# A change to a kernel

A Trainium2 kernel in raw Bass. Each change is traced through the code before it is run; then its result is given, and at the end why.

## The inputs

From the reference program:

~~~python
D_MODEL = 1024
BATCH = 1
SEQ = 512
DEPTH = 2
DEC_BATCH = 8
DEC_SEQ = 8
PAST_LEN = 4096
PAGE_SIZE = 128
N_MIXERS = 2
N_A_LAYERS = (DEPTH + 1) // 2
N_B_LAYERS = DEPTH // 2
CHUNK = 128
D_GMLP = 3 * D_MODEL
G_A = 8
GW_A = D_GMLP // G_A
D_RNN = D_MODEL
H_B = 8
BW_B = D_RNN // H_B
CONV_W = 4
LRU_C = 8.0
D_FF = ((8 * D_MODEL + 3 * 256 - 1) // (3 * 256)) * 256
EPS = 1e-6
kernel_name = "hybrid_gmlp_rglru_decode_step"
_drawn_inputs = setup_inputs
def setup_inputs(seed: int = 0) -> dict:
    key = jax.random.key(seed)
    ks = jax.random.split(key, 24)
    f32 = jnp.float32
    nrm = lambda k, shape, scale: jax.random.normal(k, shape, f32) * scale
    u = jax.random.uniform(ks[20], (N_B_LAYERS, D_RNN), f32, 0.9, 0.999)
    s = u ** (1.0 / LRU_C)
    return {
        "x_prompt": nrm(ks[0], (BATCH, SEQ, D_MODEL), 1.0),
        "x_sample": nrm(ks[1], (DEC_BATCH, DEC_SEQ, D_MODEL), 1.0),
        "state_conv": nrm(ks[2], (N_B_LAYERS, DEC_BATCH, CONV_W - 1, D_RNN), 1.0),
        "state_h": nrm(ks[3], (N_B_LAYERS, DEC_BATCH, D_RNN), 1.0),
        "norm_gains": 1.0 + nrm(ks[4], (DEPTH, 4, D_MODEL), 0.02),
        "gm_w_in": nrm(ks[5], (N_A_LAYERS, D_MODEL, 2 * D_GMLP), D_MODEL ** -0.5),
        "gm_b_in": nrm(ks[6], (N_A_LAYERS, 2 * D_GMLP), 0.02),
        "gm_ln_g": 1.0 + nrm(ks[7], (N_A_LAYERS, D_GMLP), 0.02),
        "gm_ln_b": nrm(ks[8], (N_A_LAYERS, D_GMLP), 0.02),
        "gm_w_s": nrm(ks[9], (N_A_LAYERS, G_A, CHUNK, CHUNK), CHUNK ** -0.5),
        "gm_b_s": 1.0 + nrm(ks[10], (N_A_LAYERS, G_A, CHUNK), 0.02),
        "gm_w_out": nrm(ks[11], (N_A_LAYERS, D_GMLP, D_MODEL), D_GMLP ** -0.5),
        "rg_w_in": nrm(ks[12], (N_B_LAYERS, D_MODEL, 2 * D_RNN), D_MODEL ** -0.5),
        "rg_conv_w": nrm(ks[13], (N_B_LAYERS, CONV_W, D_RNN), CONV_W ** -0.5),
        "rg_conv_b": nrm(ks[14], (N_B_LAYERS, D_RNN), 0.02),
        "rg_w_a": nrm(ks[15], (N_B_LAYERS, H_B, BW_B, BW_B), BW_B ** -0.5),
        "rg_b_a": nrm(ks[16], (N_B_LAYERS, H_B, BW_B), 0.02),
        "rg_w_x": nrm(ks[17], (N_B_LAYERS, H_B, BW_B, BW_B), BW_B ** -0.5),
        "rg_b_x": nrm(ks[18], (N_B_LAYERS, H_B, BW_B), 0.02),
        "rg_lambda": jnp.log(s) - jnp.log1p(-s),
        "rg_w_out": nrm(ks[19], (N_B_LAYERS, D_RNN, D_MODEL), D_RNN ** -0.5),
        "ffn_w_in": nrm(ks[21], (DEPTH, D_MODEL, 2 * D_FF), D_MODEL ** -0.5),
        "ffn_w_out": nrm(ks[22], (DEPTH, D_FF, D_MODEL), D_FF ** -0.5),
    }
def setup_inputs(seed=0):
    import zlib
    import numpy as np
    out = dict(_drawn_inputs(seed))
    spreads = {}
    factors = {'gm_ln_g': 2.826, 'gm_ln_b': 2.882, 'gm_b_s': 3.103, 'rg_b_a': 8.0, 'rg_b_x': 7.645}
    for name, (base, spread) in spreads.items():
        noise = np.random.default_rng([zlib.crc32(name.encode()), seed]).standard_normal(out[name].shape)
        drawn = base * np.exp(spread * noise) if base else spread * noise
        out[name] = __import__('jax').numpy.asarray(drawn.astype(out[name].dtype))
    for name, factor in factors.items():
        out[name] = (out[name] * factor).astype(out[name].dtype)
    return out
~~~

## The kernel

This version passes the check below. Parts that the changes do not touch are left out, as marked.

~~~python
from contextlib import ExitStack
import concourse.bass as bass
from concourse import mybir
F32 = mybir.dt.float32
F32R = mybir.dt.float32r
ALU = mybir.AluOpType
ACT = mybir.ActivationFunctionType
P = 128
EPS = 1e-6
BANK = 512
def plan(D, DG, DFF):
    counts = [("V", DG // 384 * 4), ("U", DG // P), ("GO", 2 * (DG // 256)), ("FI0", 2 * DFF // P),
              ("FO0", 2 * 12), ("RI", 2 * D // P), ("RO", 2 * (D // 256)), ("FI1", 2 * DFF // P),
              ("FO1", 2 * 12)]
    base, slots = {}, []
    for name, n in counts:
        base[name] = len(slots)
# ... lines 18 to 21 left out
def trunk_kernel(nc, x_prompt, x_sample, state_conv, state_h, norm_gains,
# ... lines 23 to 26 left out
    _, T, D = x_prompt.shape
    NB, NS, _ = x_sample.shape
    TS = NB * NS
    TT = T + TS
    HT = TT // 2
    KD = D // P
    DG = gm_w_out.shape[1]
    DFF = ffn_w_out.shape[1]
    GRP = gm_w_s.shape[1]
    GW = DG // GRP
    FG = GW // P
    KF = DFF // P
    CW = rg_conv_w.shape[1]
    NC = T // P
    NT = NC + 1
    assert TS == 64 and D == 1024 and GW == 384 and KF == 22 and CW == 4
# ... lines 43 to 48 stand in the diff
        def sb(name, shape, dt=F32):
            return ctx.enter_context(nc.sbuf_tensor(name, shape, dt))
        def sem(name):
            return ctx.enter_context(nc.semaphore(name))
        xT = sb("xT", [P, KD, TT])
        hh = sb("hh", [P, KD, TT], F32R)
        hl = sb("hl", [P, KD, TT], F32R)
# ... lines 56 to 60 left out
        whi = sb("whi", [P, 4, 1024], F32R)
        wlo = sb("wlo", [P, 4, 1024], F32R)
        acc = sb("acc", [P, NT * P])
        tmp = sb("tmp", [P, 3, TT])
        rb = sb("rb", [P, TT])
        par = sb("par", [P, 152])
        hist = sb("hist", [P, KD, 32])
        ident = sb("ident", [P, P])
        ones = sb("ones", [P, P])
# ... lines 70 to 73 left out
        stats = sb("stats", [P, NT, GRP, 6])
        mv = sb("mv", [P, NT, 2])
        lnr = sb("lnr", [P, NT])
# ... lines 77 to 92 stand in the diff
            return ap2.unsqueeze(2).to_broadcast([ap2.shape[0], ap2.shape[1], n])
        def halves(ap2):
            return ap2.rearrange("p (h n) -> p h n", h=2)
        def pair(m, lo=0, hi=HT):
# ... lines 97 to 99 left out
        def yt(k):
            return yb[:, bass.ds(k * TT, TT)]
# ... lines 102 to 104 left out
        xin = [wide[0:(P if c < NC else TS), c * D:(c + 1) * D] for c in range(NT)]
# ... lines 106 to 123 left out
        def xbt(h):
            return wide[:, h * XB:h * XB + TT]
        def xc(h):
            return wide[:, XC0 + h * TT:XC0 + (h + 1) * TT]
# ... lines 128 to 131 left out
        def gain(layer, i, k):
            c = (layer * 4 + i) * KD + k
            return par[:, c:c + 1]
# ... lines 135 to 137 left out
        lo_ready = sem("weights_lo_ready")
        unit_done = sem("unit_done")
        pair_free = [sem(f"pair_free{m}") for m in range(4)]
        h_pair_used = sem("h_pair_used")
        a_hi = sem("wide_hi_ready")
        a_lo = sem("wide_lo_ready")
        h_hi = sem("h_hi_ready")
        h_lo = sem("h_lo_ready")
# ... lines 146 to 151 stand in the diff
        lnrow_landed = [sem("lnrow_landed0"), sem("lnrow_landed1")]
        v_stored = [sem("v_stored0"), sem("v_stored1")]
# ... lines 154 to 158 left out
        x_turned, x_ready = sem("x_turned"), sem("x_ready")
        ws_masked, ws_turned, ws_ready = sem("ws_masked"), sem("ws_turned"), sem("ws_ready")
        sq_ready, sq_added = sem("squares_ready"), sem("squares_added")
        tok_done, std_ready, diag_ready = sem("tok_done"), sem("std_ready"), sem("diag_ready")
        rtok_ready = sem("rtok_ready")
        bc_done, rb_ready = sem("bc_done"), sem("rb_ready")
        v_tile_done, z_evicted, z_act = sem("v_tile_done"), sem("z_evicted"), sem("z_activated")
        z_stats, var_ready, lnstd_ready, ln_ready = sem("z_stats"), sem("var_ready"), sem("lnstd_ready"), sem("lnr_ready")
        ln_half, ln_done = sem("ln_half"), sem("ln_done")
        mix_done = sem("mix_done")
# ... lines 169 to 175 stand in the diff
        hb_ready = sem("half_bias_ready")
# ... lines 177 to 189 stand in the diff
        for name, add in (("U", (GRP, GRP, GRP, DG // P)), ("GO", (2,) * 4), ("FI0", (KF // 2,) * 4),
                          ("FO0", (2,) * 4), ("RI", (8,) * 4), ("RO", (2,) * 4), ("FI1", (KF // 2,) * 4),
                          ("FO1", (2,) * 4)):
            free0[name] = list(count)
# ... lines 194 to 199 stand in the diff
        KO = {"GO": DG // P, "FO0": KF, "RO": KD, "FO1": KF}
        def out_units(name):
            k = KO[name]
# ... lines 203 to 225 stand in the diff
                at = (0, 32, 40, 48, 56)[j]
                src = v if j in (2, 3) else v.rearrange("w (k p) -> (w k) p", p=P)
                sp.dma_start(praw2[at:at + r], src).then_inc(par2_landed, 16)
            sp.dma_start(sraw[0:24], state_conv[0].rearrange("b w d -> (b w) d")).then_inc(par2_landed, 16)
# ... lines 230 to 239 stand in the diff
                                 rows(wv, 2 * P * j, 2, c0, GW)).then_inc(landed[slot(4 + j)], 16)
# ... lines 241 to 247 stand in the diff
                                     rows(w, 0, KD, cols[c], P)).then_inc(landed[slot(first + c)], 16)
            def out_phase(name, w):
                units = out_units(name)
# ... lines 251 to 257 stand in the diff
                                     rows(w, k * P, nk, c0, 4 * P)).then_inc(landed[slot(first + j)], 16)
            def ffn_col(i, c):
# ... lines 260 to 273 left out
            sp.wait_ge(so_copied, 1)
            st = wide[0:36, NT * D:(NT + 1) * D]
            sp.dma_start(p_conv[0, 0], st[0:3]).then_inc(out_stored, 16)
# ... lines 277 to 287 stand in the diff
        def _(pe):
            def mm(out, w, x, start, stop):
                return pe.matmul(out, w, x, start=start, stop=stop)
            def three(m, hi_w, lo_w, k, first, last):
                a, b = ps[:, 2 * m, 0:HT], ps[:, 2 * m + 1, 0:HT]
                mm(a, hi_w, hh[:, k, 0:HT], first, False)
                mm(b, hi_w, hh[:, k, HT:TT], first, False)
                mm(a, hi_w, hl[:, k, 0:HT], False, False)
                mm(b, hi_w, hl[:, k, HT:TT], False, False)
# ... lines 297 to 324 stand in the diff
                    pe.wait_ge(lo_ready, i * 4 + (n + 1))
# ... lines 326 to 335 stand in the diff
                                pe.wait_ge(z_evicted, i * NT + (NT * (g - 1) + t + 1))
                            r = P if t < NC else TS
                            o = ps[0:r, t, 0:GW]
                            c = slice(t * P, t * P + r)
                            mm(o, hh[:, k, c], wh, k == 0, False)
                            mm(o, hl[:, k, c], wh, False, False)
                            last = mm(o, hh[:, k, c], wl, False, k == KD - 1)
# ... lines 343 to 351 stand in the diff
            for g in range(GRP):
                at = 4 * BANK + BANK + g * P if g < 4 else 6 * BANK + g * P - 4 * P
                if g == 4:
                    pe.wait_ge(rb_ready, 1)
# ... lines 356 to 404 left out
                mix(x, x % FG, (x // FG) % 2, x // FG)
            def out_phase(name):
# ... lines 407 to 438 stand in the diff
                        if k == KD - 1:
                            last.then_inc(unit_done, 1)
# ... lines 441 to 469 left out
            first_tiles("RI")
            f0 = free0["RI"]
            for u in range(4, 9):
                tile_unit(base["RI"] + u, u % 4, f0[u % 4] + u // 4, False)
# ... lines 474 to 485 left out
                tile_unit(base["RI"] + u, e % 4, f0[e % 4] + e // 4, u == 15)
# ... lines 487 to 489 left out
            out_phase("FO1")
            for k in range(KD):
# ... lines 492 to 519 stand in the diff
                    if base[name] <= n < base[name] + 24 and (n - base[name]) % 12 >= 10:
                        return 512
# ... lines 522 to 538 stand in the diff
                return wide[:, k * TT:(k + nk) * TT]
            def wide_hi(name, s):
                units = out_units(name)
                j = s % len(units)
                k, nk = units[j]
# ... lines 544 to 549 left out
                at = 2 * (j % 4)
                act.activation(hh[:, at:at + nk, :].rearrange("p k n -> p (k n)"), source(name, k, nk),
                               ACT.Copy).then_inc(a_hi, 1)
            act.wait_ge(par1_turned, 1)
            act.activation(par[:, 0:88], ps[:, 0, 0:88], ACT.Copy).then_inc(par1_ready, 1)
            split_hi(0, 2 * GW)
# ... lines 556 to 566 stand in the diff
                for t in range(NT):
                    act.wait_ge(z_evicted, i * NT + (NT * g + t + 1))
# ... lines 569 to 608 left out
            def out_phase(name):
                units = out_units(name)
                per, q = len(units), NORM[name]
                for s in range(2 * per):
# ... lines 613 to 617 left out
                    if s % per == per - 1:
                        G = s // per
# ... lines 620 to 622 left out
                        for m in range(4):
# ... lines 624 to 643 stand in the diff
            def silu(name, i, c):
                act.wait_ge(pair_free[c], i + (free0[name][c] + 1))
# ... lines 646 to 668 left out
            first_tiles("RI", 1, 0)
# ... lines 670 to 677 left out
            act.wait_ge(sp_ready, 1)
            for h in range(KD):
                e = 9 + h
                act.wait_ge(gates_done, h + 1)
# ... lines 682 to 689 stand in the diff
                act.activation(halves(xbt(h)), pair(e % 4), ACT.Tanh, scale=0.5, bias=hbx[:, h:h + 1])\
# ... lines 691 to 700 stand in the diff
                y_gelu(v, 24 + v)
            out_phase("RO")
            ffn_in("FI1", 1, "FO1")
# ... lines 704 to 709 stand in the diff
                s = slot(n)
                dve.wait_ge(hi_ready, i * per + (n + 1))
                dve.tensor_tensor(wlo[:, s, 0:width], stage[:, s, 0:width], whi[:, s, 0:width].bitcast(F32),
                                  ALU.subtract).then_inc(lo_ready, 1)
            def width_of(n):
                for name in ("FO0", "FO1"):
# ... lines 716 to 729 stand in the diff
                dve.wait_ge(rtok_ready, q + 1)
                dve.tensor_tensor(diag.rearrange("p (c t) -> p c t", c=NT),
                                  ident[:, :].unsqueeze(1).to_broadcast([P, NT, P]),
                                  bc3(rtok[:, :], P), ALU.mult).then_inc(diag_ready, 1)
# ... lines 734 to 737 left out
            def wide_lo(name, s):
                units = out_units(name)
                j = s % len(units)
                k, nk = units[j]
                at = 2 * (j % 4)
                src0 = (GATE0 if name == "RO" else 0) + k * TT
                dve.wait_ge(a_hi, AB[name] + s + 1)
# ... lines 745 to 755 stand in the diff
                if k + 1 < KD:
                    x_tile(k + 1)
                if k < 2:
# ... lines 759 to 767 stand in the diff
                    if t < NC:
                        dve.wait_ge(v_tile_done, i * NC + (NC * g + t + 1))
                    else:
                        dve.wait_ge(unit_done, i * 4 + (4 * g + 4))
# ... lines 772 to 787 left out
            def softplus():
# ... lines 789 to 803 left out
                step(dve.tensor_scalar(w[1], w[4], 2.0 / 19, None, ALU.mult))
                for odd in range(17, 1, -2):
# ... lines 806 to 812 stand in the diff
            split_lo(5, 2 * GW)
# ... lines 814 to 877 left out
            for x in (DG // P - 2, DG // P - 1):
# ... lines 879 to 885 stand in the diff
                        split_lo(n + 2, width_of(n + 2))
                    if s + 2 < 2 * per:
                        wide_lo(name, s + 2)
                    if s % per == per - 1:
# ... lines 890 to 909 stand in the diff
            def ffn_evict(name, i, c, gated0, first=False):
                n = base[name] + c
                dve.wait_ge(unit_done, i * 4 + (n + 1))
# ... lines 913 to 938 left out
            first_tiles("RI", (0, 3), 1, 0)
            n0, f0 = base["RI"], free0["RI"]
            def conv(u):
                dve.wait_ge(tap0, u + 1)
                xs = xc(u)[:, T:TT].rearrange("p (b t) -> p b t", b=NB)
                for w in range(1, CW):
# ... lines 945 to 950 left out
                        dve.wait_ge(tap_chain, 5 * u + 2 * w - 2)
# ... lines 952 to 964 stand in the diff
            def y_evict(v, e):
                dve.wait_ge(unit_done, n0 + 8 + v + 1)
# ... lines 967 to 984 left out
            for h in range(KD):
                e = 9 + KD + h
                dve.wait_ge(pair_free[e % 4], f0[e % 4] + e // 4 + 1)
# ... lines 988 to 1000 stand in the diff
            out_phase("RO")
# ... lines 1002 to 1013 stand in the diff
            pool.wait_ge(consts, 1)
            pool.affine_select(out=ident[:, :], in_=ident[:, :], compare_op=ALU.not_equal, fill=1.0,
                               base=0, pattern=[[-1, P]], channel_multiplier=1).then_inc(consts, 1)
# ... lines 1017 to 1046 left out
                    gate_u(c, i)
            with pool.Fori(0, GRP // 2 - 1) as i:
# ... lines 1049 to 1055 stand in the diff
                with pool.Fori(0, KF // 2) as i:
                    for c in range(2):
                        pool.wait_ge(f_act, i * 2 + (KF * layer + c + 1))
                        pool.wait_ge(pair_free[2 + c], i + (free0[name][2 + c] + 1))
# ... lines 1060 to 1092 left out
            with_root(1)
            for h in range(KD):
# ... lines 1095 to 1106 stand in the diff
                if h:
                    gate_h(h - 1)
# ... lines 1109 to 1115 stand in the diff
        "ffn_w_in", "ffn_w_out"]
def kernel(**inputs):
# ... lines 1118 to 1122 left out
    B, T, D = shape["x_prompt"]
    NBS, TSS, _ = shape["x_sample"]
    L, _, W, _ = shape["state_conv"]
# ... lines 1126 to 1138 left out
~~~

## The check

Each version is built for the chip and then run in the instruction-level simulator with its race detector on. The run must end, and the outputs must be finite and agree with the reference within bounds. A version can fail by a data race, a semaphore race, a deadlock, NaN or inf, wrong values, a read of memory that it has not written, or a refusal by the build. The simulator fills memory that was never written with NaN and refuses most reads of bytes that still belong to an earlier tile.

## Change 1, to the kernel above

~~~diff
--- before.py
+++ after.py
@@ -43,6 +43,8 @@
     base, slot_of = plan(D, DG, DFF)
     def slot(n):
         return slot_of[n]
+    def slot_free(n):
+        return n - 2 if base["U"] <= n < base["GO"] + 3 else n - 3
     def landings(n):
         return sum(s == slot_of[n] for s in slot_of[:n + 1])
     with ExitStack() as ctx:
@@ -77,16 +79,19 @@
         std = sb("std", [P, NT])
         rtok = sb("rtok", [P, NT])
         epsc = sb("epsc", [P, 1])
+        std_early = sb("std_early", [P, 1])
         sout = sb("sout", [P, KD, 36])
         hba = sb("hba", [P, KD])
         hbx = sb("hbx", [P, KD])
         sp2 = sb("sp2", [P, KD])
+        spm4 = sb("spm4", [P, KD])
         spw = sb("spw", [P, 5, KD])
         s8 = sb("s8", [P, 2, NB])
         ps = ctx.enter_context(nc.psum_tensor("ps", [P, 8, BANK], F32))
         wideA = wide[:, :]
         psf = ps[:, :, :].rearrange("p b n -> p (b n)")
-        TOK = ps[:, 7, 64:64 + NT]
+        def TOK(q):
+            return ps[:, 0, HT:HT + NT] if q % 2 else ps[:, 7, HT:HT + NT]
         BC = psf[:, 6 * BANK:6 * BANK + TT]
         diag = tmp[:, :, :].rearrange("p a n -> p (a n)")[:, 0:NT * P]
         def bc3(ap2, n):
@@ -146,6 +151,7 @@
         par1_landed = sem("par1_landed")
         par2_landed = sem("par2_landed")
         x_landed = sem("x_landed")
+        xs_landed = sem("x_sample_landed")
         ws_landed = sem("ws_landed")
         brow_landed = sem("brow_landed")
         bs_landed = sem("bs_landed")
@@ -169,7 +175,7 @@
         u_act = sem("u_activated")
         gated = sem("gated")
         y_tile_done, y_sq = sem("y_tile_done"), sem("y_squared")
-        t_ready, res_ready = sem("t_ready"), sem("residual_ready")
+        t_ready, x0_ready, res_ready = sem("t_ready"), sem("residual0_ready"), sem("residual_ready")
         f_act = sem("g_activated")
         ffn_gated = sem("ffn_gated")
         sp_chain, sp_exp, sp_ready = sem("sp_chain"), sem("sp_exp"), sem("sp_ready")
@@ -177,13 +183,15 @@
         pads_ready = sem("pads_ready")
         tap0, tap_chain, conv_done, tails = sem("tap0"), sem("tap_chain"), sem("conv_done"), sem("tails_saved")
         t2_ready, p1_ready = sem("t2_ready"), sem("p1_ready")
-        sqrt_ready, onep, rec_ready = sem("sqrt_ready"), sem("onep_ready"), sem("rec_ready")
+        a_ready, sqrt_ready = sem("a_ready"), sem("sqrt_ready")
         p1s_ready, b_ready, seq_ready = sem("p1s_ready"), sem("b_ready"), sem("sequences_ready")
         pool_chain = sem("pool_chain")
         scanned, rg_gated = sem("scanned"), sem("rg_gated")
         y_act = sem("y_activated")
         gates_done = sem("gates_done")
-        out_turned, out_copied, out_stored = sem("out_turned"), sem("out_copied"), sem("out_stored")
+        x_last = [sem("x_last_even"), sem("x_last_odd")]
+        out_turned, out_stored = sem("out_turned"), sem("out_stored")
+        out_act, out_dve = sem("out_copied_by_act"), sem("out_copied_by_dve")
         so_turned, so_copied = sem("so_turned"), sem("so_copied")
         free0 = {}
         count = [0, 0, 0, 0]
@@ -194,6 +202,7 @@
             count = [a + b for a, b in zip(count, add)]
         free0["END"] = list(count)
         NORM = {"V": 0, "GO": 1, "FI0": 2, "FO0": 3, "RI": 4, "RO": 5, "FI1": 6, "FO1": 7}
+        pair3_used = {1: free0["FI0"][3], 3: free0["RI"][3], 5: free0["FI1"][3], 7: free0["END"][3]}
         HSET = {"V": 0, "FI0": 1, "RI": 2, "FI1": 3}
         USED = {"GO": 0, "FO0": 1, "RO": 2, "FO1": 3}
         AB = {"GO": 0, "FO0": 24, "RO": 48, "FO1": 56}
@@ -203,23 +212,31 @@
             if k % 4 == 0:
                 return [(j, 2) for j in range(0, k, 2)]
             return [(j, 2) for j in range(0, k - 2, 2)] + [(k - 2, 1), (k - 1, 1)]
+        OUT_BANK = [0, 1, 2, 3, 6, 4, 5, 7, 0, 1]
+        def out_by_act(b):
+            return b < NT or b % 2 == 1
+        def out_tile(b):
+            hf, c = divmod(b, NT)
+            return xin[c][:, hf * 4 * P:(hf + 1) * 4 * P]
+        def out_bank(b):
+            return ps[0:P if b % NT < NC else TS, OUT_BANK[b], :]
         block = ctx.enter_context(nc.Block())
         @block.sync
         def _(sp):
             def load(n, src, width, shape, i=0, per=0):
                 dst = stage[:, slot(n), 0:width].rearrange("p (k c) -> p k c", c=shape)
-                if per or n >= 3:
-                    sp.wait_ge(lo_ready, i * per + (n - 2))
+                if n >= 4:
+                    sp.wait_ge(lo_ready, i * per + slot_free(n))
                 sp.dma_start(dst, src).then_inc(landed[slot(n)], 16)
             def rows(w, r0, nk, c0, width):
                 return w[r0:r0 + nk * P, bass.ds(c0, width)].rearrange("(k p) c -> p k c", p=P)
             sp.dma_start(praw1[0:64], norm_gains.rearrange("l i (k p) -> (l i k) p", p=P)).then_inc(par1_landed, 16)
             sp.dma_start(praw1[64:88], gm_b_in[0, 0:DG].rearrange("(k p) -> k p", p=P)).then_inc(par1_landed, 16)
+            sp.dma_start(xin[NC], x_sample.rearrange("b t d -> (b t) d")).then_inc(xs_landed, 16)
             for c in range(NC):
                 sp.dma_start(xin[c], x_prompt[0, c * P:(c + 1) * P, :]).then_inc(x_landed, 16)
-            sp.dma_start(xin[NC], x_sample.rearrange("b t d -> (b t) d")).then_inc(x_landed, 16)
             wv = gm_w_in[0]
-            for n in range(3):
+            for n in range(4):
                 load(n, rows(wv, 2 * P * n, 2, DG, GW), 2 * GW, GW)
             sp.dma_start(brow, gm_b_in[0, DG:2 * DG].partition_broadcast(P)).then_inc(brow_landed, 16)
             for j, (v, r) in enumerate(((rg_conv_w[0], 32), (rg_conv_b, 8), (rg_b_a[0], 8), (rg_b_x[0], 8), (rg_lambda, 8))):
@@ -230,10 +247,9 @@
             sp.dma_start(sraw[24:32], state_h[0]).then_inc(par2_landed, 16)
             sp.dma_start(wraw, gm_w_s[0].rearrange("g t s -> t g s")).then_inc(ws_landed, 16)
             sp.dma_start(bsrow[:, :, :], gm_b_s[0].partition_broadcast(P)).then_inc(bs_landed, 16)
-            load(3, rows(wv, 2 * P * 3, 2, DG, GW), 2 * GW, GW)
             with sp.Fori(0, GRP - 1) as i:
                 c0 = sp.snap(i * GW + (DG + GW))
-                seen = [sp.snap(i * 4 + (4 + j - 2)) for j in range(4)]
+                seen = [sp.snap(i * 4 + slot_free(4 + j)) for j in range(4)]
                 for j in range(4):
                     sp.wait_ge(lo_ready, seen[j])
                     sp.dma_start(stage[:, slot(4 + j), 0:2 * GW].rearrange("p (k c) -> p k c", c=GW),
@@ -241,7 +257,7 @@
             def in_phase(first, w, col, iters, per):
                 with sp.Fori(0, iters) as i:
                     cols = [sp.snap(col(i, c)) for c in range(per)]
-                    seen = [sp.snap(i * per + (first + c - 2)) for c in range(per)]
+                    seen = [sp.snap(i * per + slot_free(first + c)) for c in range(per)]
                     for c in range(per):
                         sp.wait_ge(lo_ready, seen[c])
                         sp.dma_start(stage[:, slot(first + c), :].rearrange("p (k c) -> p k c", c=P),
@@ -251,7 +267,7 @@
                 first, per = base[name], len(units)
                 with sp.Fori(0, 2) as i:
                     c0 = sp.snap(i * (4 * P))
-                    seen = [sp.snap(i * per + (first + j - 2)) for j in range(per)]
+                    seen = [sp.snap(i * per + slot_free(first + j)) for j in range(per)]
                     for j, (k, nk) in enumerate(units):
                         sp.wait_ge(lo_ready, seen[j])
                         sp.dma_start(stage[:, slot(first + j), 0:nk * 4 * P].rearrange("p (k c) -> p k c", c=4 * P),
@@ -277,11 +293,13 @@
             sp.dma_start(s_conv[0].rearrange("b w d -> (b w) d"), st[3:27]).then_inc(out_stored, 16)
             sp.dma_start(p_h[0], st[27:28]).then_inc(out_stored, 16)
             sp.dma_start(s_h[0], st[28:36]).then_inc(out_stored, 16)
-            for c in range(NT):
-                sp.wait_ge(out_copied, (5 + c) if c < NC else 10)
+            for b in range(2 * NT):
+                hf, c = divmod(b, NT)
+                on_act = out_by_act(b)
+                sp.wait_ge(out_act if on_act else out_dve, sum(out_by_act(x) == on_act for x in range(b + 1)))
                 dst = y_prompt[0, c * P:(c + 1) * P, :] if c < NC else y_sample.rearrange("b t d -> (b t) d")
-                sp.dma_start(dst, xin[c]).then_inc(out_stored, 16)
-            sp.wait_ge(out_stored, 16 * (4 + NT))
+                sp.dma_start(dst[:, hf * 4 * P:(hf + 1) * 4 * P], out_tile(b)).then_inc(out_stored, 16)
+            sp.wait_ge(out_stored, 16 * (4 + 2 * NT))
             for b in range(2):
                 sp.wait_ge(v_stored[b], 16 * (GRP // 2))
         @block.tensor
@@ -297,28 +315,33 @@
                 mm(a, lo_w, hh[:, k, 0:HT], False, last)
                 return mm(b, lo_w, hh[:, k, HT:TT], False, last)
             def token_sums(q):
-                pe.wait_ge(sq_added, 9 * (q + 1))
                 for c in range(NT):
-                    last = mm(TOK[:, c:c + 1], acc[:, c * P:(c + 1) * P], ones[:, 0:1], True, True)
+                    if c in (0, 2):
+                        pe.wait_ge(sq_added, 8 * q + (7 if c == 0 else 8))
+                    last = mm(TOK(q)[:, c:c + 1], acc[:, c * P:(c + 1) * P], ones[:, 0:1], True, True)
                 last.then_inc(tok_done, 1)
             def spread(q):
                 pe.wait_ge(diag_ready, q + 1)
-                for c in range(NT):
-                    r = P if c < NC else TS
-                    last = mm(BC[:, c * P:c * P + r], ones[0:r, :], diag[0:r, c * P:c * P + r], True, True)
-                last.then_inc(bc_done, 1)
+                if q % 2:
+                    pe.wait_ge(pair_free[3], pair3_used[q])
+                mm(BC[:, 0:T], ones[:, :], diag[:, 0:T], True, True)
+                mm(BC[:, T:TT], ones[0:TS, :], diag[0:TS, T:TT], True, True).then_inc(bc_done, 1)
             pe.wait_ge(consts, 3)
             pe.wait_ge(par1_landed, 32)
             pe.transpose(ps[:, 0, 0:88], praw1, ident[0:88, 0:88]).then_inc(par1_turned, 1)
-            pe.wait_ge(x_landed, 16 * NT)
+            pe.wait_ge(xs_landed, 16)
             for k in range(KD):
-                if k >= 3:
-                    pe.wait_ge(x_ready, k - 2)
-                for c in range(NT):
-                    r = P if c < NC else TS
-                    at = 2 * BANK * (1 + k % 3) + c * P
-                    last = pe.transpose(psf[:, at:at + r], xin[c][:, k * P:(k + 1) * P], ident[0:r, 0:r])
+                last = pe.transpose(ps[:, 7, k * TS:(k + 1) * TS], xin[NC][:, k * P:(k + 1) * P], ident[0:TS, 0:TS])
+            last.then_inc(x_turned, 1)
+            pe.wait_ge(x_landed, 16 * NC)
+            def turn_x(k):
+                if k >= 2:
+                    pe.wait_ge(x_ready, k)
+                for c in range(NC):
+                    last = pe.transpose(ps[:, 5 + k % 2, c * P:(c + 1) * P], xin[c][:, k * P:(k + 1) * P], ident[:, :])
                 last.then_inc(x_turned, 1)
+            turn_x(0)
+            turn_x(1)
             def v_group(g, first, i=0):
                 for j in range(4):
                     n = 4 * g + j
@@ -326,10 +349,14 @@
                     for kk in range(2):
                         k = 2 * j + kk
                         if first:
+                            if k and k + 1 < KD:
+                                turn_x(k + 1)
                             pe.wait_ge(h_lo, k + 1)
                         wh = whi[:, slot(n), kk * GW:(kk + 1) * GW]
                         wl = wlo[:, slot(n), kk * GW:(kk + 1) * GW]
                         for t in range(NT):
+                            if k == KD - 1 and first and t == 3:
+                                token_sums(0)
                             if k == 0 and first and t == 0:
                                 pe.wait_ge(par1_ready, 1)
                             if k == 0 and not first:
@@ -343,9 +370,7 @@
                             if k == KD - 1 and t < NC:
                                 last.then_inc(v_tile_done, 1)
                     last.then_inc(unit_done, 1)
-            pe.wait_ge(x_ready, KD)
             v_group(0, True)
-            token_sums(0)
             v_group(1, False)
             spread(0)
             pe.wait_ge(ws_masked, 1)
@@ -407,32 +432,48 @@
                 units = out_units(name)
                 first, per = base[name], len(units)
                 with pe.Fori(0, 2) as i:
-                    for j, (k0, nk) in enumerate(units):
-                        n = first + j
-                        pe.wait_ge(lo_ready, i * per + (n + 1))
+                    def part(j, kk, m):
+                        k, at = units[j][0] + kk, kk * 4 * P + m * P
+                        return three(m, whi[:, slot(first + j), at:at + P], wlo[:, slot(first + j), at:at + P],
+                                     2 * (j % 4) + kk, k == 0, k == KO[name] - 1)
+                    for j in range(per - 2):
+                        pe.wait_ge(lo_ready, i * per + (first + j + 1))
                         pe.wait_ge(a_lo, i * per + (AB[name] + j + 1))
-                        for kk in range(nk):
-                            k = k0 + kk
+                        for kk in range(units[j][1]):
                             for m in range(4):
-                                if k == 0:
+                                if j == 0 and kk == 0:
                                     pe.wait_ge(pair_free[m], i + free0[name][m])
-                                at = kk * 4 * P + m * P
-                                last = three(m, whi[:, slot(n), at:at + P], wlo[:, slot(n), at:at + P],
-                                             2 * (j % 4) + kk, k == 0, k == KO[name] - 1)
-                                if k == KO[name] - 1 and m < 3:
-                                    last.then_inc(y_tile_done, 1)
+                                last = part(j, kk, m)
                         last.then_inc(unit_done, 1)
+                    pe.wait_ge(lo_ready, i * per + (first + per))
+                    pe.wait_ge(a_lo, i * per + (AB[name] + per))
+                    for m in range(4):
+                        for j in (per - 2, per - 1):
+                            for kk in range(units[j][1]):
+                                last = part(j, kk, m)
+                            if m == 3:
+                                last.then_inc(unit_done, 1)
+                        if m < 3:
+                            last.then_inc(y_tile_done, 1)
                 token_sums(NORM[name])
                 spread(NORM[name])
             def first_tiles(name):
                 n, q, h0 = base[name], NORM[name], KD * HSET[name]
+                def part(m, k):
+                    return three(m, whi[:, slot(n + m), k * P:(k + 1) * P], wlo[:, slot(n + m), k * P:(k + 1) * P],
+                                 k, k == 0, k == KD - 1)
+                pe.wait_ge(h_hi, h0 + 1)
                 for m in range(3):
                     pe.wait_ge(lo_ready, n + m + 1)
                     pe.wait_ge(pair_free[m], free0[name][m])
-                def part(m, k):
-                    return three(m, whi[:, slot(n + m), k * P:(k + 1) * P], wlo[:, slot(n + m), k * P:(k + 1) * P],
-                                 k, k == 0, k == KD - 1)
-                for k in range(KD):
+                    for w in (whi, wlo):
+                        for j in range(2):
+                            mm(ps[:, 2 * m + j, 0:HT], w[:, slot(n + m), 0:P], hh[:, 0, j * HT:(j + 1) * HT], w is whi, False)
+                pe.wait_ge(h_lo, h0 + 1)
+                for m in range(3):
+                    for j in range(2):
+                        mm(ps[:, 2 * m + j, 0:HT], whi[:, slot(n + m), 0:P], hl[:, 0, j * HT:(j + 1) * HT], False, False)
+                for k in range(1, KD):
                     pe.wait_ge(h_lo, h0 + k + 1)
                     for m in range(2):
                         last = part(m, k)
@@ -492,28 +533,24 @@
                 last = pe.transpose(ps[0:36, 4 + k // 4, (k % 4) * P:(k % 4 + 1) * P], sout[:, k, :], ident[:, :])
             last.then_inc(so_turned, 1)
             for k in range(KD):
-                pe.wait_ge(res_ready, KD * 3 + k + 1)
+                pe.wait_ge(x_last[k % 2], k // 2 + 1)
                 if k == 4:
                     pe.wait_ge(so_copied, 1)
-                for c in range(NC):
-                    last = pe.transpose(ps[:, c + 4 * (k // 4), (k % 4) * P:(k % 4 + 1) * P],
-                                        xT[:, k, c * P:(c + 1) * P], ident[:, :])
+                    pe.wait_ge(out_act, 2)
+                for c in range(NT):
+                    r = P if c < NC else TS
+                    last = pe.transpose(out_bank(c + NT * (k // 4))[:, (k % 4) * P:(k % 4 + 1) * P],
+                                        xT[:, k, c * P:c * P + r], ident[:, :])
                     if k % 4 == 3:
                         last.then_inc(out_turned, 1)
-            for hf in range(2):
-                pe.wait_ge(out_copied, 4 * hf + 1)
-                for k in range(4 * hf, 4 * hf + 4):
-                    last = pe.transpose(ps[0:TS, 4 * hf, (k % 4) * P:(k % 4 + 1) * P],
-                                        xT[:, k, T:TT], ident[:, :])
-                last.then_inc(out_turned, 1)
         @block.scalar
         def _(act):
             def split_hi(n, width=1024, i=0, per=0):
                 s = slot(n)
                 turns = {0: 0, 4: 1, 6: 2}[per]
                 act.wait_ge(landed[s], i * (16 * turns) + 16 * landings(n))
-                if per or n >= 3:
-                    act.wait_ge(unit_done, i * per + (n - 2))
+                if n >= 4:
+                    act.wait_ge(unit_done, i * per + slot_free(n))
                 act.activation(whi[:, s, 0:width], stage[:, s, 0:width], ACT.Copy).then_inc(hi_ready, 1)
             def width_of(n):
                 for name in ("FO0", "FO1"):
@@ -522,17 +559,22 @@
                 return 1024
             def std_of(q):
                 act.wait_ge(tok_done, q + 1)
-                act.activation(std[:, :], TOK, ACT.Sqrt, scale=1.0 / D, bias=epsc[:, 0:1]).then_inc(std_ready, 1)
+                act.activation(std[:, :], TOK(q), ACT.Sqrt, scale=1.0 / D, bias=epsc[:, 0:1]).then_inc(std_ready, 1)
             def rb_of(q):
                 act.wait_ge(bc_done, q + 1)
                 act.activation(rb[:, :], BC, ACT.Copy).then_inc(rb_ready, 1)
             def square(q, r, src):
-                if r >= 3:
-                    act.wait_ge(sq_added, 9 * q + r - 1)
-                act.activation(tmp[:, r % 3, :], src, ACT.Square).then_inc(sq_ready, 1)
+                if r >= 4:
+                    act.wait_ge(sq_added, 8 * q + r - 3)
+                dst = tmp[:, r % 3, :] if r else acc[:, 0:TT]
+                if r < KD - 1:
+                    act.activation(halves(dst), src(0, 2), ACT.Square).then_inc(sq_ready, 1)
+                else:
+                    for j in range(2):
+                        act.activation(halves(dst)[:, j:j + 1, :], src(j, j + 1), ACT.Square).then_inc(sq_ready, 1)
             def h_tile(q, k, layer, i):
                 act.activation(hh[:, k, :], xT[:, k, :], ACT.Copy, scale=gain(layer, i, k)).then_inc(h_hi, 1)
-                square(q, k, xT[:, k, :])
+                square(q, k, lambda lo, hi: halves(xT[:, k, :])[:, lo:hi, :])
             def source(name, k, nk):
                 if name == "RO":
                     return wide[:, GATE0 + k * TT:GATE0 + (k + nk) * TT]
@@ -556,11 +598,10 @@
             split_hi(1, 2 * GW)
             act.wait_ge(par1_ready, 1)
             for k in range(KD):
-                act.wait_ge(x_ready, k + 1)
+                act.wait_ge(x_ready, k + 2)
                 h_tile(0, k, 0, 0)
-                if k == 4:
-                    split_hi(2, 2 * GW)
-            split_hi(3, 2 * GW)
+                if k in (2, 4):
+                    split_hi(1 + k // 2, 2 * GW)
             act.wait_ge(consts, 3)
             std_of(0)
             def v_gelu(g, i=0):
@@ -624,20 +665,23 @@
                             if m < 3:
                                 act.wait_ge(y_tile_done, 6 * USED[name] + 3 * G + m + 1)
                             else:
+                                if G:
+                                    act.activation(std_early[:, :], epsc[:, :], ACT.Sqrt)
                                 act.wait_ge(unit_done, n + 1)
+                            square(q, 4 * G + m, lambda lo, hi: ps[:, 2 * m + lo:2 * m + hi, 0:HT])
                             act.activation(halves(yt(4 * G + m)), pair(m), ACT.Copy).then_inc(pair_free[m], 1)
-                        for m in range(4):
-                            act.wait_ge(pair_free[m], free0[name][m] + G + 1)
-                            square(q, 4 * G + m, yt(4 * G + m))
                 std_of(q)
+                if base[name] + 2 * per < base["END"]:
+                    split_hi(base[name] + 2 * per + 2)
                 rb_of(q)
             def first_tiles(name, layer, i):
                 q, n = NORM[name], base[name]
                 for k in range(KD):
-                    act.wait_ge(res_ready, KD * (HSET[name] - 1) + k + 1)
+                    if k == 0:
+                        act.wait_ge(x0_ready, HSET[name])
+                    else:
+                        act.wait_ge(res_ready, (KD - 1) * (HSET[name] - 1) + k)
                     h_tile(q, k, layer, i)
-                    if k == 1:
-                        split_hi(n + 2)
                 std_of(q)
                 split_hi(n + 3)
                 rb_of(q)
@@ -682,8 +726,6 @@
                 act.activation(halves(yt(h)), pair(e % 4), ACT.Tanh, scale=0.5, bias=hba[:, h:h + 1])\
                    .then_inc(pair_free[e % 4], 1)
             for h in range(KD):
-                act.wait_ge(pair_free[(9 + h) % 4], f0[(9 + h) % 4] + (9 + h) // 4 + 1)
-                act.activation(yt(h), yt(h), ACT.Tanh, scale=sp2[:, h:h + 1], bias=sp2[:, h:h + 1]).then_inc(t2_ready, 1)
                 e = 9 + KD + h
                 act.wait_ge(gates_done, KD + h + 1)
                 act.wait_ge(tails, h + 1)
@@ -691,10 +733,17 @@
                    .then_inc(pair_free[e % 4], 1)
             for h in range(KD):
                 act.wait_ge(p1_ready, h + 1)
+                act.wait_ge(pair_free[(9 + h) % 4], f0[(9 + h) % 4] + (9 + h) // 4 + 1)
+                act.activation(xc(h), yt(h), ACT.Tanh, scale=sp2[:, h:h + 1], bias=sp2[:, h:h + 1]).then_inc(t2_ready, 1)
+                act.activation(yt(h), yt(h), ACT.Exp, scale=spm4[:, h:h + 1], bias=spm4[:, h:h + 1]).then_inc(a_ready, 1)
+                if h == 3:
+                    split_hi(n0 + 8 + 1 + 2)
+            for h in range(KD):
                 act.wait_ge(t2_ready, h + 1)
-                act.activation(xc(h), yt(h), ACT.Sqrt).then_inc(sqrt_ready, 1)
+                act.activation(xc(h), xc(h), ACT.Sqrt, scale=0.25).then_inc(sqrt_ready, 1)
             for v in range(1, KD):
-                split_hi(n0 + 8 + v + 2)
+                if v > 1:
+                    split_hi(n0 + 8 + v + 2)
                 if v == KD - 1:
                     wide_hi("RO", 0)
                     wide_hi("RO", 1)
@@ -704,6 +753,10 @@
             out_phase("FO1")
             act.wait_ge(so_turned, 1)
             act.activation(wide[0:36, NT * D:(NT + 1) * D], psf[0:36, 4 * BANK:6 * BANK], ACT.Copy).then_inc(so_copied, 1)
+            for b in range(2 * NT):
+                if out_by_act(b):
+                    act.wait_ge(out_turned, b + 1)
+                    act.activation(out_tile(b), out_bank(b), ACT.Copy).then_inc(out_act, 1)
         @block.vector
         def _(dve):
             def split_lo(n, width=1024, i=0, per=0):
@@ -716,14 +769,15 @@
                     if base[name] <= n < base[name] + 24 and (n - base[name]) % 12 >= 10:
                         return 512
                 return 1024
-            def clear_sums(q):
-                if q:
-                    dve.wait_ge(tok_done, q)
-                dve.memset(acc[:, :], 0.0).then_inc(sq_added, 1)
             def add_squares(q, r):
-                dve.wait_ge(sq_ready, 8 * q + r + 1)
-                dve.wait_ge(sq_added, 9 * q + r + 1)
-                dve.tensor_tensor(acc[:, 0:TT], acc[:, 0:TT], tmp[:, r % 3, :], ALU.add).then_inc(sq_added, 1)
+                if r == 0:
+                    return
+                if r >= 2:
+                    dve.wait_ge(sq_added, 8 * q + r - 1)
+                parts = [(0, TT)] if r < KD - 1 else [(0, HT), (HT, TT)]
+                for j, (lo, hi) in enumerate(parts):
+                    dve.wait_ge(sq_ready, 9 * q + r + j + 1)
+                    dve.tensor_tensor(acc[:, lo:hi], acc[:, lo:hi], tmp[:, r % 3, lo:hi], ALU.add).then_inc(sq_added, 1)
             def diag_of(q):
                 dve.wait_ge(std_ready, q + 1)
                 dve.reciprocal(rtok[:, :], std[:, :]).then_inc(rtok_ready, 1)
@@ -745,11 +799,12 @@
                 dve.tensor_tensor(hl[:, at:at + nk, :].rearrange("p k n -> p (k n)"), wide[:, src0:src0 + nk * TT],
                                   hh[:, at:at + nk, :].rearrange("p k n -> p (k n)").bitcast(F32),
                                   ALU.subtract).then_inc(a_lo, 1)
-            clear_sums(0)
+            dve.memset(acc[:, TT:NT * P], 0.0)
+            dve.wait_ge(x_turned, 1)
+            dve.tensor_copy(xT[:, :, T:TT], ps[:, 7, :].rearrange("p (k n) -> p k n", k=KD)).then_inc(x_ready, 1)
             def x_tile(k):
-                dve.wait_ge(x_turned, k + 1)
-                at = 2 * BANK * (1 + k % 3)
-                dve.tensor_copy(xT[:, k, :], psf[:, at:at + TT]).then_inc(x_ready, 1)
+                dve.wait_ge(x_turned, k + 2)
+                dve.tensor_copy(xT[:, k, 0:T], ps[:, 5 + k % 2, :]).then_inc(x_ready, 1)
             x_tile(0)
             dve.wait_ge(par1_ready, 1)
             for k in range(KD):
@@ -759,9 +814,8 @@
                     split_lo(k, 2 * GW)
                 h_low(k, 0, 0, 0)
                 add_squares(0, k)
-                if k == 4:
-                    split_lo(2, 2 * GW)
-            split_lo(3, 2 * GW)
+                if k in (2, 4):
+                    split_lo(1 + k // 2, 2 * GW)
             diag_of(0)
             def v_evict(g, i=0):
                 for t in range(NT):
@@ -806,7 +860,8 @@
                     step(dve.scalar_tensor_tensor(w[1], w[1], 2.0 / odd, w[4], ALU.add, ALU.mult))
                 step(dve.scalar_tensor_tensor(w[1], w[1], 2.0, w[3], ALU.add, ALU.mult))
                 step(dve.scalar_tensor_tensor(w[2], w[0], 0.0, w[1], ALU.max, ALU.add))
-                dve.tensor_scalar(sp2[:, :], w[2], 2.0, None, ALU.mult).then_inc(sp_ready, 1)
+                dve.tensor_scalar(sp2[:, :], w[2], 2.0, None, ALU.mult)
+                dve.tensor_scalar(spm4[:, :], w[2], -4.0, None, ALU.mult).then_inc(sp_ready, 1)
                 dve.tensor_scalar(hba[:, :], par[:, BA0:BA0 + KD], 0.5, None, ALU.mult)
                 dve.tensor_scalar(hbx[:, :], par[:, BX0:BX0 + KD], 0.5, None, ALU.mult).then_inc(hb_ready, 1)
             split_lo(4, 2 * GW)
@@ -879,7 +934,6 @@
                 mix_evict(x, x, x // FG)
             def out_phase(name):
                 per, q = len(out_units(name)), NORM[name]
-                clear_sums(q)
                 for s in range(2 * per):
                     n = base[name] + s
                     if n + 2 < base["END"]:
@@ -890,20 +944,24 @@
                         for m in range(4):
                             add_squares(q, 4 * (s // per) + m)
                 diag_of(q)
-                dve.wait_ge(rb_ready, q + 1)
-            def normed(k, layer, i):
-                dve.scalar_tensor_tensor(yt(k), yt(k), gain(layer, i, k), rb[:, :], ALU.mult, ALU.mult).then_inc(t_ready, 1)
+                if base[name] + 2 * per < base["END"]:
+                    split_lo(base[name] + 2 * per + 2)
+            def normed(q, k, layer, i, last=False):
+                if k < 2:
+                    dve.wait_ge(rb_ready if k else bc_done, q + 1)
+                dve.scalar_tensor_tensor(yt(k), yt(k), gain(layer, i, k), rb[:, :] if k else BC, ALU.mult, ALU.mult)\
+                   .then_inc(t_ready, 1)
+                if k == 0 or last and k % 2 == 0:
+                    dve.wait_ge(t_ready, KD * (q // 2) + k + 1)
+                    dve.tensor_tensor(xT[:, k, :], xT[:, k, :], yt(k), ALU.add).then_inc(x_last[0] if last else x0_ready, 1)
             def first_tiles(name, post, layer, i):
                 q, n = NORM[name], base[name]
-                normed(0, *post)
-                clear_sums(q)
+                normed(q - 1, 0, *post)
                 for k in range(KD):
                     if k + 1 < KD:
-                        normed(k + 1, *post)
+                        normed(q - 1, k + 1, *post)
                     h_low(k, q, layer, i)
                     add_squares(q, k)
-                    if k == 1:
-                        split_lo(n + 2)
                 diag_of(q)
                 split_lo(n + 3)
                 dve.wait_ge(rb_ready, q + 1)
@@ -952,13 +1010,9 @@
                     dve.scalar_tensor_tensor(xs, xb_s(u)[:, :, w:w + NS], tap, xs, ALU.mult, ALU.add)\
                        .then_inc(tap_chain if w < CW - 1 else conv_done, 1)
             def head(h):
-                dve.wait_ge(sqrt_ready, h + 1)
-                dve.tensor_scalar(yt(h), yt(h), 1.0, None, ALU.add).then_inc(onep, 1)
-                dve.wait_ge(onep, h + 1)
-                dve.reciprocal(yt(h), yt(h)).then_inc(rec_ready, 1)
-                dve.wait_ge(rec_ready, h + 1)
+                dve.wait_ge(a_ready, h + 1)
                 dve.wait_ge(p1s_ready, h + 1)
-                dve.tensor_tensor(xbt(h), xbt(h), yt(h), ALU.mult).then_inc(b_ready, 1)
+                dve.scalar_tensor_tensor(xbt(h), yt(h), 1.0, xbt(h), ALU.add, ALU.mult).then_inc(b_ready, 1)
             def scan(h):
                 dve.wait_ge(seq_ready, h + 1)
                 dve.tensor_tensor_scan(xc(h), yt(h), xbt(h), 0.0, ALU.mult, ALU.add).then_inc(scanned, 1)
@@ -988,13 +1042,15 @@
                 dve.scalar_tensor_tensor(xbt(h), xbt(h), 1.0, xc(h), ALU.add, ALU.mult).then_inc(p1_ready, 1)
             for v in range(1, KD):
                 split_lo(n0 + 8 + v + 2)
-                head(v - 1)
-                if v >= 2:
-                    scan(v - 2)
                 if v == KD - 1:
+                    head(KD - 2)
                     wide_lo("RO", 0)
                     wide_lo("RO", 1)
                 y_evict(v, 24 + v)
+                if v < KD - 1:
+                    head(v - 1)
+                if v >= 2:
+                    scan(v - 2)
             head(KD - 1)
             scan(KD - 2)
             scan(KD - 1)
@@ -1002,12 +1058,11 @@
             ffn_in("FI1", (1, 1), 1, "FO1")
             out_phase("FO1")
             for k in range(KD):
-                normed(k, 1, 3)
-            for b in range(10):
-                dve.wait_ge(out_turned, b + 1)
-                c, hf = (b % 4, b // 4) if b < 8 else (NC, b - 8)
-                r = P if c < NC else TS
-                dve.tensor_copy(xin[c][:, 512 * hf:512 * hf + 512], ps[0:r, (c % 4) + 4 * hf, :]).then_inc(out_copied, 1)
+                normed(NORM["FO1"], k, 1, 3, last=True)
+            for b in range(2 * NT):
+                if not out_by_act(b):
+                    dve.wait_ge(out_turned, b + 1)
+                    dve.tensor_copy(out_tile(b), out_bank(b)).then_inc(out_dve, 1)
         @block.gpsimd
         def _(pool):
             pool.memset(ident[:, :], 0.0).then_inc(consts, 1)
@@ -1049,7 +1104,7 @@
                 u_body(i)
             u_body(GRP // 2 - 1, last=True)
             def residual(n):
-                for k in range(KD):
+                for k in range(1, KD):
                     pool.wait_ge(t_ready, KD * n + k + 1)
                     pool.tensor_tensor(xT[:, k, :], xT[:, k, :], yt(k), ALU.add).then_inc(res_ready, 1)
             def ffn_gate(name, layer):
@@ -1095,12 +1150,10 @@
                 pool.wait_ge(b_ready, h + 1)
                 a0 = yt(h)[:, T:TT].rearrange("p (b t) -> p b t", b=NB)[:, :, 0]
                 b0 = xbt(h)[:, T:TT].rearrange("p (b t) -> p b t", b=NB)[:, :, 0]
-                pool.tensor_scalar(yt(h), yt(h), 2.0, -1.0, ALU.mult, ALU.add).then_inc(pool_chain, 1)
-                pool.wait_ge(pool_chain, 3 * h + 1)
                 pool.tensor_tensor(s8[:, h % 2, :], a0, hist[:, h, 24:32], ALU.mult).then_inc(pool_chain, 1)
-                pool.wait_ge(pool_chain, 3 * h + 2)
+                pool.wait_ge(pool_chain, 2 * h + 1)
                 pool.tensor_tensor(b0, b0, s8[:, h % 2, :], ALU.add).then_inc(pool_chain, 1)
-                pool.wait_ge(pool_chain, 3 * h + 3)
+                pool.wait_ge(pool_chain, 2 * h + 2)
                 pool.memset(a0, 0.0).then_inc(seq_ready, 1)
                 if h + 2 < KD:
                     with_root(h + 2)
@@ -1109,7 +1162,9 @@
             gate_h(KD - 1)
             residual(2)
             ffn_gate("FI1", 1)
-            residual(3)
+            for k in range(1, KD, 2):
+                pool.wait_ge(t_ready, KD * 3 + k + 1)
+                pool.tensor_tensor(xT[:, k, :], xT[:, k, :], yt(k), ALU.add).then_inc(x_last[1], 1)
 _INS = ["x_prompt", "x_sample", "state_conv", "state_h", "norm_gains",
         "gm_w_in", "gm_b_in", "gm_ln_g", "gm_ln_b", "gm_w_s", "gm_b_s", "gm_w_out",
         "rg_w_in", "rg_conv_w", "rg_conv_b", "rg_w_a", "rg_b_a", "rg_w_x", "rg_b_x", "rg_lambda", "rg_w_out",
~~~

### Trace

1. Hunks in order.
   - `slot_free`: reuse distance for `stage`/`whi`/`wlo`.
   - `std_early`, `spm4`; `TOK(q)` moves to bank 7 or bank 0, column HT=288.
   - New semaphores `xs_landed`, `x0_ready`, `a_ready`, `x_last`, `out_act`, `out_dve`; `pair3_used`; `OUT_BANK`.
   - SP: sample load first, four V loads unwaited, ten output stores.
   - PE: token sums, `spread` in two matmuls, x transposes in banks 5, 6, 7, from `turn_x(2)` on inside `v_group`, out_phase tail by m, `first_tiles` k=0 split, final transposes.
   - ACT: squares from PSUM, r=0 into `acc`, Exp for a, earlier splits, output copies.
   - DVE: `add_squares`, `normed` reading BC for k=0, residual adds, shorter `head`.
   - Pool: `residual` from k=1, one op fewer per head.

2. Slots. V has 32 units, so U=32 and GO=56. `slot_free` gives n-2 for 32..58, else n-3. A count of n-3 covers units up to n-4, right for a four-slot cycle; n-2 covers n-3, right for three. The body of `plan` is left out. `turns = {0: 0, 4: 1, 6: 2}` shows four slots for period 4 and three for period 6, which fits U on three slots, with GO+0..GO+2 still three away from U's last units. Units 0..3 are first uses and need no wait. Nothing printed contradicts the function.

3. First x tiles. The sample transposes fill bank 7 (8·64=512 columns) and raise `x_turned` to 1; DVE copies them and raises `x_ready` to 1. `turn_x(k)` waits `x_ready >= k`, which covers tiles up to k-2, the previous user of bank 5+k%2. `x_tile(k)` waits `k + 2`, matching. V accumulates in banks 0..4, so no zero region is shared with 5..7. Could PE and DVE block each other? At PE k=1, `turn_x(2)` needs tile 0; DVE at k=1 needs that turn, which PE reaches after `h_lo` 1 and unit 0, both given by DVE at k=0. At k=2, unit 1 comes from DVE k=1. At k=4, unit 2 comes from k=2; at k=6, unit 3 comes from k=4, and turn 7 then serves `x_tile(7)`. No cycle.

4. Squares. Per q, `sq_ready` rises 7+2=9 and `sq_added` 6+2=8. At r=1 the wait is 9q+2: squares 0 (in `acc`) and 1. At r=7 the waits are 9q+8 and 9q+9. ACT at r=4 waits 8q+1, when add 1 has freed tmp[1]; r=3 uses tmp[0], untouched by r=0. Token sums c=0,1 need columns 0..255, inside the first half, count 8q+7; c=2 takes 8q+8. The pad memset of `acc` carries no increment, but it precedes the counted adds on the strict-FIFO VectorE queue. ACT overwrites `acc` for q only after `std_of(q-1)` waited on `tok_done`. All counts agree.

5. TOK in bank 0 for odd q. Does PE write bank 0 while ACT reads pair 0? The sums wait for the first half of square 7, issued after both reads of pairs 0..2 on ACT, which is strict FIFO. `spread` then waits `pair3_used`, so pair 3 has been copied before banks 6 and 7 are written. For q=1 that is the count after GO, the right one. Closed.

6. out_phase tail. PE needs `lo_ready` and `a_lo` for units per-2 and per-1 before m=0. `split_hi(n)` needs units up to n-4, already finished by the j loop. Then m=0..2 need nothing from ACT, and m=3 signals both units. Units +2 of the next phase are split in the tails of the ACT and DVE out_phase, before `first_tiles` needs them. No hang seen.

7. RG-LRU. The old a was 2/(1+T)-1 with T=tanh(x), which is exp(-2x), x=2w(1+t); `spm4` = -4w gives the same. The old factor sqrt(T)/(1+T) equals sqrt(0.25T)·(a+1). Tanh writes `xc(h)` after `p1_ready`, so DVE has read it. Pool's chain is two per head, waits 2h+1 and 2h+2, consistent. Before DVE's `wide_lo("RO", 1)`, scans 0..4 are issued, covering k=0..3. Closed.

8. BC now has two readers. ACT: `act.wait_ge(bc_done, q + 1)` then the copy of BC to `rb`. DVE k=0: `dve.wait_ge(rb_ready if k else bc_done, q + 1)` then `rb[:, :] if k else BC`. Both start on the same count and nothing orders one before the other. The Trainium skill's PSUM page says ScalarE and VectorE reads of one bank and quadrant together raise PSUM_COLLISION, reads against reads included. Both read banks 6 and 7 on all partitions, so this is a bank conflict on the chip; whether the simulator counts two reads is not shown.

9. Who releases bank 6 afterwards? After odd q=1, 3, 5, `first_tiles` starts in banks 0..5, and TOK of the next q waits for squares that ACT issues after `rb_of`. Those are safe. The end differs. For FO1, q=7, PE runs the `sout` transposes into banks 4 and 5, then k=0 of the last loop: `pe.wait_ge(x_last[k % 2], k // 2 + 1)`, i.e. `x_last[0] >= 1`. With c=4 the target is `out_bank(4)`, and `OUT_BANK[4]` is 6: PE writes ps[0:64, 6, 0:128].

10. Does `x_last[0] >= 1` imply that ACT has finished `rb_of(7)`? The increment comes from DVE's add in `normed(7, 0, ..., last=True)`. Before it DVE waits `bc_done` 8 and `t_ready` 25, its own count. `rb_ready` 8 is first waited for in `normed` k=1, after that add. Pool is not in the k=0 chain. PE's waits `so_copied` and `out_act >= 2` apply only at k=4. Between `out_phase("FO1")` and this loop the `sout` loop stands complete and holds no wait on `rb_ready`. So ACT's read of ps bank 6, columns 0..511, and PE's write of columns 0..127 on partitions 0..63 have no semaphore path. DVE's own BC read is ordered; ACT's is not. Usual timing has ACT done first, but that is not an order. At k=1 `x_last[1]` runs through Pool, `t_ready` and `rb_ready`, so only k=0 is open.

11. Output rest. Banks 4 and 5 are reused after `so_copied`, 0 and 1 after `out_act` 2. ACT copies b=0..5, 7, 9; DVE copies 6 and 8; SP's per-engine counts match. Stores total 4+10. Closed.

12. Ranking: the unordered bank accesses to BC stand, first the ACT/DVE double read of step 8 (if counted), then the certain write against read of step 10. Both are accesses nothing orders; the values would come out right in simulated time. Step 10 exists on every schedule for a detector that follows semaphores; one that only compares times could miss it. The forecast is a data race in PSUM.

Verdict before the run: it fails with a data race (chance of passing: 32 in 100).

### Result

The version failed with a data race.

~~~text
PsumBankConflict: PSUM bank conflict (core 0): Activation READ(ps) and the earlier DVE READ(ps) both use PSUM bank 6, partitions 0-31, and nothing orders them: the earlier instruction is DVE instruction #406 and engine Activation is only synchronized with DVE instructions through #404.
Prior Instruction I-9254 : DVE TensorScalarPtr wait:S[bc_done]>=2 out=[dt.float32@yb_set:[[4608, 128], [1, 576]]] in=[dt.float32@yb_set:[[4608, 128], [1, 576]], dt.float32@par_set+8:[[152, 128], [1, 1]], dt.float32@ps_set+3072:[[4096, 128], [1, 576]]] op0=AluOpType.mult reverse0=False op1=AluOpType.mult reverse1=False apply_transpose=False is_tensor_scalar_addr=False is_scalar_tensor_tensor=True is_tensor_tensor_scan=False negate_second_output=False  update:S[t_ready]++1
Current Instruction I-7370 : ACT Activation wait:S[bc_done]>=2 out=[dt.float32@rb_set:[[576, 128], [1, 576]]] in=[dt.float32@ps_set+3072:[[4096, 128], [1, 576]], 0, 1, 0] func=ActivationFunctionType.Copy  update:S[rb_ready]++1
~~~

## Trying a fix

Step 8 found this: ACT I-7370 (`rb_of`) and DVE I-9254 (`normed`, k=0) both wait only `bc_done` 2 and read BC at ps offset 3072, bank 6. Reading `rb` after `rb_ready` removes DVE's read and also closes step 10 through `x_last[0]`.

~~~diff
--- before.py
+++ after.py
@@ -948,7 +948,7 @@
                     split_lo(base[name] + 2 * per + 2)
             def normed(q, k, layer, i, last=False):
-                if k < 2:
-                    dve.wait_ge(rb_ready if k else bc_done, q + 1)
-                dve.scalar_tensor_tensor(yt(k), yt(k), gain(layer, i, k), rb[:, :] if k else BC, ALU.mult, ALU.mult)\
+                if k == 0:
+                    dve.wait_ge(rb_ready, q + 1)
+                dve.scalar_tensor_tensor(yt(k), yt(k), gain(layer, i, k), rb[:, :], ALU.mult, ALU.mult)\
                    .then_inc(t_ready, 1)
                 if k == 0 or last and k % 2 == 0:
~~~

BC keeps ACT as its only reader, and the wait on `rb_ready` orders every later `x0_ready` and `x_last[0]` after ACT's copy, so PE's write to bank 6 is ordered too. No count changes, and ACT issues `rb_of` before it waits on `x0_ready`, so no cycle appears. The run stopped at q=1, so a second fault in the reordered RG-LRU part or the output tail could still have been hidden; that is the main risk. Chance of passing: 78 in 100.

The patched version passed the check.

The run confirms that the detector finds no unordered access once DVE reads `rb`; the patched version was not run on a chip. The patch cures the fault but gives up the direct read of BC. Holding `rb_of` back on `t_ready` for odd q would keep that read, but PE would then need its own `rb_ready` wait before `out_bank(4)`. Step 10's gap was never tested alone.

## Why change 1 failed

The rule that decides the case is in the Trainium skill's PSUM page: two engines on one bank and quadrant must be ordered, reads against reads included. Before the change DVE waited for `rb_ready` and read the SBUF copy, so ACT alone read BC.

The fault could show on a chip: the page reports status 1004 and wrong data for overlapping ScalarE and VectorE reads, and both start on one signal. Not run on a chip.

The trace in hindsight. The forecast of a data race in PSUM was right. Step 8 decided it, and the result settles its open doubt: the simulator does count two reads. Recounted: 9 `sq_ready` and 8 `sq_added` per norm, `t_ready` 25, `OUT_BANK[4]` = 6, 14 stores.

Step 10's second fault is real by the printed waits, though the failing run stopped earlier and did not show it. The patched version lacks it, since DVE there waits for `rb_ready` 8 before the k=0 add that raises `x_last[0]`. Step 2 rested partly on the left-out body of `plan`, and steps 6, 7 and 9 partly on left-out loops.

To carry over. When a change lets a second engine read a PSUM result directly instead of its SBUF copy, check that the two engines' reads of the same bank and quadrant are ordered with each other, and that the next write there is ordered after both.
